# A change to a kernel

A Trainium2 kernel in raw Bass. Each change is traced through the code before it is run; then its result is given, and at the end why.

## The inputs

From the reference program:

~~~python
D_MODEL = 1024
BATCH = 1
SEQ = 128
DEPTH = 1
DEC_BATCH = 1
DEC_SEQ = 256
PAST_LEN = 128
GRID_W = 64
N_HEADS = 16
QK_NOPE_DIM = 64
QK_ROPE_DIM = 32
V_DIM = 64
Q_LORA = 384
KV_LORA = 256
ROPE_BASE = 10000.0
Q_BLOCK = 128
ATTN_SCALE = 1.0 / math.sqrt(QK_NOPE_DIM + QK_ROPE_DIM)
CONV_C = D_MODEL
CONV_K = 31
CONV_PAD = CONV_K // 2
N_EXPERTS = 64
TOP_K = 8
N_GROUPS = 8
TOPK_GROUPS = 4
EXPERT_FF = 256
ROUTED_SCALE = 2.5
EPS = 1e-6
N_MOD = 6
IN_COLS = Q_LORA + KV_LORA + QK_ROPE_DIM + 2 * CONV_C + 2 * D_MODEL
SPLITS = [Q_LORA, Q_LORA + KV_LORA, Q_LORA + KV_LORA + QK_ROPE_DIM,
          Q_LORA + KV_LORA + QK_ROPE_DIM + 2 * CONV_C]
kernel_name = "hybrid_mla_conformer_moe_dit_step"
_drawn_inputs = setup_inputs
def setup_inputs(seed: int = 0) -> dict:
    key = jax.random.key(seed)
    ks = iter(jax.random.split(key, 40))
    def nrm(shape, scale=1.0):
        return jax.random.normal(next(ks), shape, jnp.float32) * scale
    def gain(shape):
        return 1.0 + 0.05 * jax.random.normal(next(ks), shape, jnp.float32)
    L, D = DEPTH, D_MODEL
    return {
        'x_prompt': nrm((BATCH, SEQ, D)),
        'x_sample': nrm((DEC_BATCH, DEC_SEQ, D)),
        'cache_ckv': nrm((DEC_BATCH, L, PAST_LEN, KV_LORA)),
        'cache_krope': nrm((DEC_BATCH, L, PAST_LEN, QK_ROPE_DIM)),
        'c': nrm((DEC_BATCH, D)),
        'c_ctx': nrm((D,)),
        'mod_w': nrm((L, D, N_MOD * D), 0.5 * D ** -0.5),
        'mod_b': nrm((L, N_MOD * D), 0.02),
        'norm1_g': gain((L, D)),
        'w_in': nrm((L, D, IN_COLS), D ** -0.5),
        'q_norm_g': gain((L, Q_LORA)),
        'w_uq': nrm((L, Q_LORA, N_HEADS * (QK_NOPE_DIM + QK_ROPE_DIM)), Q_LORA ** -0.5),
        'kv_norm_g': gain((L, KV_LORA)),
        'w_ukv': nrm((L, KV_LORA, N_HEADS * (QK_NOPE_DIM + V_DIM)), KV_LORA ** -0.5),
        'w_o_attn': nrm((L, N_HEADS * V_DIM, D), (N_HEADS * V_DIM) ** -0.5),
        'conv_w': nrm((L, CONV_K, CONV_C), CONV_K ** -0.5),
        'conv_b': nrm((L, CONV_C), 0.02),
        'conv_ln_g': gain((L, CONV_C)),
        'conv_ln_b': nrm((L, CONV_C), 0.02),
        'w_pw2': nrm((L, CONV_C, D), CONV_C ** -0.5),
        'w_out': nrm((L, D, D), D ** -0.5),
        'norm2_g': gain((L, D)),
        'router_w': nrm((L, D, N_EXPERTS), D ** -0.5),
        'router_bias': nrm((L, N_EXPERTS), 0.01),
        'exp_w_gate': nrm((L, N_EXPERTS, D, EXPERT_FF), D ** -0.5),
        'exp_w_up': nrm((L, N_EXPERTS, D, EXPERT_FF), D ** -0.5),
        'exp_w_down': nrm((L, N_EXPERTS, EXPERT_FF, D), EXPERT_FF ** -0.5),
        'sh_w_gate': nrm((L, D, EXPERT_FF), D ** -0.5),
        'sh_w_up': nrm((L, D, EXPERT_FF), D ** -0.5),
        'sh_w_down': nrm((L, EXPERT_FF, D), EXPERT_FF ** -0.5),
        'final_g': gain((D,)),
    }
def setup_inputs(seed=0):
    import zlib
    import numpy as np
    out = dict(_drawn_inputs(seed))
    spreads = {}
    factors = {'cache_ckv': 3.012,
     'cache_krope': 4.772,
     'q_norm_g': 8.0,
     'conv_b': 4.098,
     'conv_ln_g': 2.872,
     'conv_ln_b': 4.268}
    for name, (base, spread) in spreads.items():
        noise = np.random.default_rng([zlib.crc32(name.encode()), seed]).standard_normal(out[name].shape)
        drawn = base * np.exp(spread * noise) if base else spread * noise
        out[name] = __import__('jax').numpy.asarray(drawn.astype(out[name].dtype))
    for name, factor in factors.items():
        out[name] = (out[name] * factor).astype(out[name].dtype)
    return out
~~~

## The kernel

This version passes the check below. Parts that the changes do not touch are left out, as marked.

~~~python
from contextlib import ExitStack
import concourse.bass as bass
from concourse import mybir
F32 = mybir.dt.float32
F32R = mybir.dt.float32r
I32 = mybir.dt.int32
ALU = mybir.AluOpType
ACT = mybir.ActivationFunctionType
AX = mybir.AxisListType.X
P = 128
D = 1024
KD = D // P
NT = 3
T = NT * P
# ... lines 15 to 22 left out
CW = 400
ZW = CW + CK - 1
NE, FF, TOPK, NG = 64, 256, 8, 8
EPS = 1e-6
# ... lines 27 to 31 left out
UNROLL = 8
NO_TOKEN = 4096
# ... lines 34 to 56 left out
    it = [("mod", b, h) for b in range(4) for h in range(2)]
# ... lines 58 to 108 left out
def hybrid_step(nc, x_prompt, x_sample, cache_ckv, cache_krope, c, c_ctx, mod_w, mod_b, norm1_g, w_in,
# ... lines 110 to 119 left out
    with ExitStack() as ctx:
        base = 16512
        def sb(name, shape, off_kb, dt=F32):
            return nc.alloc_sbuf_tensor_at(name, shape, dt, offset=base + int(off_kb * 1024))
        def sem(name):
            return ctx.enter_context(nc.semaphore(name))
        def dram(name, shape):
            return nc.dram_tensor(name, shape, F32, kind="Internal").ap()
# ... lines 128 to 131 left out
        A = 80
# ... lines 133 to 136 left out
        stat = sb("stat", [P, 64], A + 5)
# ... lines 138 to 185 left out
        g1 = sb("g1", [P, 2, D], A + 89)
        x1 = sb("x1", [P, NT, D], A + 97)
        xt = sb("xt", [P, 2, 512], A + 109)
        g2row = sb("g2row", [P, D], A + 120)
        a2 = sb("a2", [P, 2, D], A + 25)
        b2 = sb("b2", [P, 2, D], A + 33)
        g2 = sb("g2", [P, 2, D], A + 41)
        h2p = sb("h2p", [P, NT, D], A + 53)
        junk2 = sb("junk2", [P, D], A + 113)
        h2h = sb("h2h", [P, KD, T], A + 81, F32R)
        h2l = sb("h2l", [P, KD, T], A + 109, F32R)
        R = A + 9
        pos3 = sb("pos3", [P, NT, NJ], R)
# ... lines 199 to 205 stand in the diff
        rgate = sb("rgate", [P, NT, NE], R + 10)
        rgs = sb("rgs", [P, NT, 16], R + 10.75)
        rgr = sb("rgr", [P, NT, 16], R + 11)
        rt8 = sb("rt8", [P, NT, 8], R + 11.25)
        rk8 = sb("rk8", [P, NT, 8], R + 11.375)
        rgm = sb("rgm", [P, NT, 8], R + 11.5)
        rsum = sb("rsum", [P, NT], R + 11.625)
# ... lines 213 to 216 left out
        shy = sb("shy", [P, NT, D], A + 97)
        raw += [sb(f"raw{i}", [P, IW], A + 25 + 8 * (i - 4)) for i in (4, 5)]
        hi += [sb(f"hi{i}", [P, IW], A + 41 + 8 * (i - 3), F32R) for i in (3, 4, 5)]
        lo += [sb(f"lo{i}", [P, IW], A + 65 + 8 * (i - 3), F32R) for i in (3, 4, 5)]
        xg = [sb(f"xg{i}", [P, D], A + 89 + 4 * i) for i in range(2)]
        xgh = [sb(f"xgh{i}", [P, KD, P], A + 109 + 8 * i, F32R) for i in range(2)]
# ... lines 223 to 247 stand in the diff
            return zb[:, conv_slot(k), 0:CW]
        def swished(k):
            return zh[:, conv_slot(k), 0:T]
        def cst_of(name, rows=P):
            a, b = at[name]
            return con[0:rows, a:b]
        ident, before, ones, iota = (cst_of(n) for n in ("ident", "before", "ones", "iota"))
        cosv = cst_of("cos").rearrange("p (t a f) -> p t a f", t=2, a=2)
        sinv = cst_of("sin").rearrange("p (t a f) -> p t a f", t=2, a=2)
        token = cst_of("token")
# ... lines 258 to 264 left out
        filled = [sem(f"bank_filled{i}") for i in range(8)]
# ... lines 266 to 289 left out
        x1_out = sem("x1_out")
        h2d_out = sem("h2d_out")
        h2h_done, h2l_done = sem("h2h_done"), sem("h2l_done")
        rsc_done, mask_done, rtab_done = sem("rsc_done"), sem("mask_done"), sem("rtab_done")
# ... lines 294 to 296 left out
        ghi_done, glo_done, dhi_done, dlo_done = (
            sem(n) for n in ("ghi_done", "glo_done", "dhi_done", "dlo_done"))
        oh_done, list_filled, list_done = sem("oh_done"), sem("list_filled"), sem("list_done")
        gathered = [sem(f"gathered{i}") for i in range(2)]
        xgz_done = sem("xgz_done")
        xt_filled, xgh_done, xgl_done = sem("xt_filled"), sem("xgh_done"), sem("xgl_done")
        gu_filled, sg_done, hd_done = sem("gu_filled"), sem("sg_done"), sem("hd_done")
        ht_filled, hdh_done, hdl_done = sem("ht_filled"), sem("hdh_done"), sem("hdl_done")
# ... lines 305 to 314 stand in the diff
            ins.then_inc(s, 1)
            eng.wait_ge(s, seq[key])
        def got(eng, g):
            b, n = use[g]
            eng.wait_ge(filled[b], n + 1)
            return psum[b]
        def read_by(g):
            k = g[0]
            n = g[1] if len(g) > 1 else 0
            return {
# ... lines 325 to 340 left out
                "pos": lambda: (rtab_done, 1), "list": lambda: (list_done, n + 1),
# ... lines 342 to 344 left out
        def wait_used(eng, i):
# ... lines 346 to 350 left out
            if kind in ("lat", "uq", "wout"):
                last = (kind, a, 2)
            elif kind in ("gate", "wo", "pw2"):
                last = ({"gate": "gl"}.get(kind, kind), 2 * a + 1)
            else:
                last = {"mod": ("mod", a), "conv": ("cg", a), "uk": ("uk", 7), "uv": ("uv", 3, 1),
# ... lines 357 to 366 left out
        def uses(i, k):
            return i * (UNROLL // 2) + (k // 2 + 1)
        def rounds_of(eng):
            return eng.value_load(rounds_i[0:1, 0:1], min_val=NE // UNROLL - 2, max_val=ROUNDS * NE // UNROLL - 2) + 1
        def in_order(eng, step):
            eng.wait_ge(rtab_done, 1)
            last = rounds_of(eng)
            for k in range(UNROLL):
                step(0, k)
            with eng.Fori(1, last) as i:
                for k in range(UNROLL):
                    step(i, k)
            for k in range(UNROLL + 3):
                step(last, k, left=UNROLL - k)
            return last
        def from_step(j, first):
            return not isinstance(j, int) or j >= first
        def value(eng, v):
            return v if isinstance(v, int) else eng.to_reg(v)
# ... lines 386 to 395 left out
        def cond_of(t):
            return 0 if t == 0 else 1
        block = ctx.enter_context(nc.Block())
        @block.sync
        def _(sp):
# ... lines 401 to 427 left out
            def load(i):
# ... lines 429 to 432 left out
                dst = cut(raw[s], n)
                src = src_of(n)
                if src is not None:
                    sp.dma_start(dst, src.rearrange("(k p) n -> p k n", p=P)).then_inc(raw_in[s], 16)
# ... lines 437 to 448 left out
                elif n[0] == "router":
                    sp.dma_start(dst, router_w[0].rearrange("(p k) n -> p k n", k=KD)).then_inc(raw_in[s], 16)
                elif n[0] == "shgu":
                    for w, src2 in enumerate((sh_w_gate, sh_w_up)):
                        v = src2[0].rearrange("(p k) n -> p k n", k=KD)[:, 4 * n[1]:4 * n[1] + 4, :]
                        sp.dma_start(dst[:, :, FF * w:FF * w + FF], v).then_inc(raw_in[s], 16)
                elif n[0] == "shd":
                    sp.dma_start(dst, sh_w_down[0].rearrange("(p k) n -> p k n", k=2)).then_inc(raw_in[s], 16)
# ... lines 457 to 460 left out
            sp.dma_start(gkv[:, :], kv_norm_g.partition_broadcast(P)).then_inc(small_in, 16)
            sp.dma_start(rbias[:, :], router_bias.partition_broadcast(P)).then_inc(small_in, 16)
            sp.dma_start(lat[:, 3, QL:QL + KVL], cache_ckv[0, 0]).then_inc(small_in, 16)
            sp.dma_start(kr[:, 3 * RD:4 * RD], cache_krope[0, 0]).then_inc(small_in, 16)
            for i in range(4, NI):
# ... lines 466 to 472 left out
                if items[i] == ("wout", 0, 1):
# ... lines 474 to 479 left out
                    sp.dma_start(g2row[:, :], norm2_g.partition_broadcast(P)).then_inc(g2row_in, 16)
# ... lines 481 to 483 left out
            def load_gate_up(i, k):
                j = i * UNROLL + k
                one = expert_of(j)
                for q in range(2):
                    s = 3 * (k % 2) + q
                    if from_step(j, 2):
                        sp.wait_ge(glo_done, 2 * (j - 2) + (q + 1))
# ... lines 491 to 494 left out
            def load_down(i, k):
                j, s = i * UNROLL + k, 3 * (k % 2) + 2
                if from_step(j, 2):
                    sp.wait_ge(dlo_done, j - 1)
                sv = exp_w_down[0, expert_of(j)].rearrange("a (p k) n -> (a p) (k n)", k=2)
                sp.dma_start(raw[s][:, :], sv).then_inc(xraw_in[s], 16)
            def step(i, k, left=99):
# ... lines 502 to 507 left out
            sp.wait_ge(lo_done, NI - 1)
            load_down(0, 0)
            sp.wait_ge(lo_done, NI)
            sp.wait_ge(h2_done, NT)
# ... lines 512 to 549 stand in the diff
            pool.memset(zb[:, :, :], 0.0).then_inc(zpad_done, 1)
            pool.wait_ge(latn_done, 2 * NT)
            pool.dma_start(new_ckv[0, 0], lat[:, 0, QL:QL + KVL]).then_inc(cks_out, 16)
            pool.dma_start(new_krope[0, 0], lat[:, 0, QL + KVL:LATW]).then_inc(cks_out, 16)
            pool.wait_ge(krT_done, 1)
            pool.tensor_copy(kT[ND:HD, 1:H, :], kT[ND:HD, 0:1, :].to_broadcast([RD, H - 1, 512])).then_inc(krep_done, 1)
# ... lines 556 to 558 left out
            pool.dma_start(x1_d, x1[:, :, :]).then_inc(x1_out, 16)
# ... lines 560 to 563 left out
            pool.dma_start(g2_d, g2[:, :, :]).then_inc(spill_out, 16)
            def gather(i, k):
                j = i * UNROLL + k
                listed, turned = value(pool, j + 1), value(pool, j - 1)
                pool.wait_ge(rtab_done, 1)
                pool.wait_ge(list_done, listed)
# ... lines 570 to 585 stand in the diff
                    gather(i, k + 3)
                if from_step(j, 3):
                    scatter(i, k - 3)
            got(pool, ("shgu", 2))
            for u in range(2):
# ... lines 591 to 595 left out
            in_order(pool, step)
        @block.scalar
        def _(act):
# ... lines 599 to 619 left out
            def mod_rows(b, dst):
                g = ("mod", b)
                p = got(act, g)
                act.activation(dst, p[0:4, :], ACT.Copy).then_inc(mod_done, 1)
            for b in range(4):
# ... lines 625 to 627 left out
                if b == 0:
                    act.wait_ge(x_in, 32)
                    for t in range(NT):
                        if t:
                            act.wait_ge(ssq_done, t)
                        act.activation(junk[:, :], x[:, t, :], ACT.Square,
                                       accum_out=stat[:, t:t + 1]).then_inc(ssq_done, 1)
                if b == 1:
                    act.wait_ge(rms_v, 1)
                    act.activation(stat[:, 8:11], stat[:, 4:7], ACT.Sqrt).then_inc(rms_a, 1)
# ... lines 638 to 647 left out
            for t in range(NT):
                act.activation(junk[:, 0:QL], lat[:, t, 0:QL], ACT.Square, accum_out=stat[:, 16 + t:17 + t]).then_inc(ssq_done, 1)
                act.wait_ge(ssq_done, NT + 2 * t + 1)
                act.activation(junk[:, 0:KVL], lat[:, t, QL:QL + KVL], ACT.Square, accum_out=stat[:, 19 + t:20 + t]).then_inc(ssq_done, 1)
                act.wait_ge(ssq_done, NT + 2 * t + 2)
            act.wait_ge(rms_v, 2)
            act.activation(stat[:, 32:38], stat[:, 24:30], ACT.Sqrt).then_inc(rms_a, 1)
# ... lines 655 to 704 left out
            def exps(h):
                for t in range(NT):
# ... lines 707 to 711 left out
                    act.activation(pr[:, h % 3, a:a + w], p[:, 0:w], ACT.Exp, scale=SCALE,
                                   bias=mx[:, h % 2, t:t + 1],
                                   accum_out=mx[:, h % 2, 4 + t:5 + t]).then_inc(exp_done, 1)
# ... lines 715 to 737 left out
            for k in range(KD):
# ... lines 739 to 741 left out
                act.activation(sq[:, k % 2, :], conv_out(k), ACT.Square).then_inc(sq_done, 1)
# ... lines 743 to 761 left out
            def rows_of(v, dst):
                for cc in range(2):
                    for b in range(2):
                        p = got(act, ("bc", v, cc, b))
                        act.activation(dst[:, cc, 512 * b:512 * b + 512], p[:, :], ACT.Copy).then_inc(bc_a, 1)
# ... lines 767 to 771 left out
            for t in range(NT):
# ... lines 773 to 775 left out
                act.activation(junk2[:, :], x1[:, t, :], ACT.Square, accum_out=stat[:, 40 + t:41 + t]).then_inc(ssq2_done, 1)
                act.wait_ge(r2v, t + 1)
                act.activation(stat[:, 48 + t:49 + t], stat[:, 44 + t:45 + t], ACT.Sqrt).then_inc(r2a, 1)
# ... lines 779 to 783 left out
            for t in range(NT):
                p = got(act, ("rt", t))
                act.activation(rsc[:, t, :], p[:, 0:NE], ACT.Sigmoid).then_inc(rsc_done, 1)
# ... lines 787 to 791 left out
            def gate_up_hi(i, k, q):
                j, s = i * UNROLL + k, 3 * (k % 2) + q
                act.wait_ge(xraw_in[s], uses(i, k) * 32)
                if from_step(j, 2):
                    act.wait_ge(gu_filled, j - 1)
                src = raw[s][:, :].rearrange("p (w k n) -> p k w n", w=2, k=4)
                dst = hi[s][:, :].rearrange("p (k w n) -> p k w n", w=2, k=4)
                act.activation(dst, src, ACT.Copy).then_inc(ghi_done, 1)
            def down_hi(i, k):
                j, s = i * UNROLL + k, 3 * (k % 2) + 2
                act.wait_ge(xraw_in[s], uses(i, k) * 16)
                if from_step(j, 2):
                    act.wait_ge(dn_filled, j - 1)
                act.activation(hi[s][:, :], raw[s][:, :], ACT.Copy).then_inc(dhi_done, 1)
            def turn_hi(i, k):
                j = i * UNROLL + k
                act.wait_ge(xt_filled, j + 1)
                if from_step(j, 2):
                    act.wait_ge(gu_filled, j - 1)
# ... lines 811 to 813 left out
            def gate_act(i, k):
                j = i * UNROLL + k
                act.wait_ge(gu_filled, j + 1)
# ... lines 817 to 819 left out
            def hidden_hi(i, k):
                j = i * UNROLL + k
                act.wait_ge(ht_filled, j + 1)
                if from_step(j, 2):
                    act.wait_ge(dn_filled, j - 1)
                act.activation(hdh[k % 2][:, :], psum[4][:, 0:FF], ACT.Copy).then_inc(hdh_done, 1)
            def rows_out(i, k):
                j = i * UNROLL + k
                act.wait_ge(dn_filled, j + 1)
                if from_step(j, 2):
                    act.wait_ge(scattered[k % 2], uses(i, k - 2) * 16)
                act.activation(ys[k % 2][:, 0:512], psum[6][:, :], ACT.Copy)
                act.activation(ys[k % 2][:, 512:D], psum[7][:, :], ACT.Copy).then_inc(ys_done, 1)
            def step(i, k, left=99):
                j = i * UNROLL + k
                if from_step(j, 1) and left >= 0:
                    gate_act(i, k - 1)
                if from_step(j, 2) and left >= -1:
# ... lines 838 to 840 left out
                if from_step(j, 3):
# ... lines 842 to 844 left out
                if from_step(j, 1) and left >= 0:
# ... lines 846 to 853 left out
            act.wait_ge(x1_out, 16)
            act.wait_ge(h2_done, NT)
            for t in range(NT):
                for b in range(2):
                    p = got(act, ("shd", t, b))
                    act.activation(shy[:, t, 512 * b:512 * b + 512], p[:, :], ACT.Copy).then_inc(shy_done, 1)
# ... lines 860 to 874 stand in the diff
        def _(dve):
            def split(i):
                if i >= NI:
                    return
# ... lines 879 to 881 left out
                dve.tensor_tensor(lo[(i - NI) % NHL][:, 0:k * w], raw[(i - NI) % NRAW][:, 0:k * w],
                                  hi[(i - NI) % NHL][:, 0:k * w].bitcast(F32), ALU.subtract).then_inc(lo_done, 1)
            dve.wait_ge(cst_done, 2)
            for cc in range(2):
                dve.tensor_tensor(cst[:, :].rearrange("p (k r) -> p k r", r=4)[:, :, 2 * cc + 1],
                                  silc[:, 8 * cc:8 * cc + 8],
                                  cst[:, :].rearrange("p (k r) -> p k r", r=4)[:, :, 2 * cc].bitcast(F32),
                                  ALU.subtract).then_inc(cst_done, 1)
            split(0)
            split(1)
            for i in range(8):
                split(i + 2)
                if i == 1:
                    dve.wait_ge(ssq_done, NT)
                    dve.tensor_scalar(stat[:, 4:7], stat[:, 0:3], 1.0 / D, EPS, ALU.mult, ALU.add).then_inc(rms_v, 1)
                if i == 3:
                    dve.wait_ge(rms_a, 1)
                    dve.reciprocal(stat[:, 12:15], stat[:, 8:11]).then_inc(rstd_done, 1)
                    dve.wait_ge(rstd_done, 1)
                    for t in range(NT):
                        dve.tensor_scalar(xn[:, t, :], x[:, t, :], stat[:, 12 + t:13 + t], None, ALU.mult).then_inc(xn_done, 1)
# ... lines 903 to 905 left out
            for cc in range(2):
                dve.scalar_tensor_tensor(out=abv[:, 0, cc, :], in0=pv[:, 1, cc, :], scalar=1.0,
                                         in1=vt[:, V_G1:V_G1 + 8], op0=ALU.add, op1=ALU.mult).then_inc(ab1_done, 1)
            dve.tensor_copy(abv[:, 1, :, :], pv[:, 0, :, :]).then_inc(ab1_done, 1)
            dve.wait_ge(ab1_done, 3)
            for k in range(KD):
# ... lines 912 to 918 left out
                if k:
                    dve.wait_ge(fhi_done, k)
                    dve.tensor_tensor(hTl[:, k - 1, :], ftmp[:, (k - 1) % 2, :], hTh[:, k - 1, :].bitcast(F32),
                                      ALU.subtract).then_inc(flo_done, 1)
            dve.wait_ge(fhi_done, KD)
            dve.tensor_tensor(hTl[:, KD - 1, :], ftmp[:, (KD - 1) % 2, :], hTh[:, KD - 1, :].bitcast(F32),
                              ALU.subtract).then_inc(flo_done, 1)
# ... lines 926 to 931 left out
            dve.tensor_scalar(stat[:, 27:30], stat[:, 19:22], 1.0 / KVL, EPS, ALU.mult, ALU.add).then_inc(rms_v, 1)
            dve.wait_ge(rms_a, 2)
            dve.reciprocal(stat[:, 32:38], stat[:, 32:38]).then_inc(rstd_done, 1)
            dve.wait_ge(rstd_done, 2)
            for t in range(NT):
                dve.tensor_scalar(lat[:, t, 0:QL], lat[:, t, 0:QL], stat[:, 32 + t:33 + t], None, ALU.mult).then_inc(latn_done, 1)
                dve.scalar_tensor_tensor(out=lat[:, t, QL:QL + KVL], in0=lat[:, t, QL:QL + KVL],
                                         scalar=stat[:, 35 + t:36 + t], in1=gkv[:, :],
                                         op0=ALU.mult, op1=ALU.mult).then_inc(latn_done, 1)
# ... lines 941 to 959 left out
            def conv_tap(j, k):
                src, dst = zb[:, j + 1, k:k + CW], conv_out(j)
# ... lines 962 to 1055 left out
            for k in range(KD):
                dve.wait_ge(ahi_done, k + 1)
                dve.tensor_tensor(aTl[:, k, :], aT[:, k, :], aTh[:, k, :].bitcast(F32), ALU.subtract).then_inc(alo_done, 1)
            def gated(k):
                p = got(dve, ("wo", k))
                dve.tensor_tensor(m[:, k, :], p[:, 0:T], siga[:, k, :], ALU.mult).then_inc(m_done, 1)
            p = got(dve, ("mean",))
            dve.wait_ge(conv_step, KD * CK)
            for k in range(KD):
                dve.scalar_tensor_tensor(out=conv_out(k), in0=p[:, 0:CW], scalar=-1.0 / D, in1=conv_out(k),
                                         op0=ALU.mult, op1=ALU.add).then_inc(cen_done, 1)
# ... lines 1067 to 1073 left out
            dve.tensor_scalar(sq[:, 0, :], p[:, 0:CW], 1.0 / D, EPS, ALU.mult, ALU.add).then_inc(lnv_done, 1)
            dve.wait_ge(lns_done, 1)
            link(dve, "v", dve.reciprocal(lnr[:, :], sq[:, 1, :]))
            for k in range(KD):
                dve.tensor_tensor(conv_out(k), conv_out(k), lnr[:, :], ALU.mult).then_inc(zn_done, 1)
                if k:
                    dve.wait_ge(znh_done, k)
                    dve.tensor_tensor(znl[:, k - 1, :], zf[:, (k - 1) % 2, :], swished(k - 1).bitcast(F32),
                                      ALU.subtract).then_inc(znl_done, 1)
            dve.wait_ge(znh_done, KD)
            dve.tensor_tensor(znl[:, KD - 1, :], zf[:, (KD - 1) % 2, :], swished(KD - 1).bitcast(F32),
                              ALU.subtract).then_inc(znl_done, 1)
# ... lines 1086 to 1092 left out
            for j in range(4):
                split(item_no[("pw2", j)] + 2)
                for k in (2 * j, 2 * j + 1):
                    p = got(dve, ("pw2", k))
                    link(dve, "v", dve.tensor_tensor(mt[:, k % 2, :], p[:, 0:T], sigc[:, k, :], ALU.mult))
                    dve.tensor_tensor(m[:, k, :], m[:, k, :], mt[:, k % 2, :], ALU.add).then_inc(m_done, 1)
                    dve.wait_ge(mh_done, k + 1)
                    dve.tensor_tensor(ml[:, k, :], m[:, k, :], mh[:, k, :].bitcast(F32), ALU.subtract).then_inc(ml_done, 1)
            dve.wait_ge(g2row_in, 16)
            for cc in range(2):
                for b in range(2):
                    g = ("bc", 4, cc, b)
                    p = got(dve, g)
                    dve.scalar_tensor_tensor(out=a2[:, cc, 512 * b:512 * b + 512], in0=p[:, :], scalar=1.0,
                                             in1=g2row[:, 512 * b:512 * b + 512], op0=ALU.add,
                                             op1=ALU.mult).then_inc(bc_v, 1)
            def normed2(t):
                dve.wait_ge(ssq2_done, t + 1)
                dve.tensor_scalar(stat[:, 44 + t:45 + t], stat[:, 40 + t:41 + t], 1.0 / D, EPS, ALU.mult, ALU.add).then_inc(r2v, 1)
# ... lines 1112 to 1114 left out
                cc = cond_of(t)
# ... lines 1116 to 1119 left out
                dve.tensor_tensor(v, v, b2[:, cc, :].rearrange("t (p c) -> t p c", c=KD), ALU.add).then_inc(h2_done, 1)
            dve.wait_ge(xr_in, 32)
            dve.wait_ge(bc_a, 8)
            for b in range(2):
                split(item_no[("wout", b, 0)] + 2)
                split(item_no[("wout", b, 1)] + 2)
                for t in range(NT):
                    p = got(dve, ("wout", b, t))
                    cols = slice(512 * b, 512 * b + 512)
# ... lines 1129 to 1132 left out
                    dve.tensor_tensor(x1[:, t, cols], x1[:, t, cols], xt[:, u, :], ALU.add).then_inc(x1_done, 1)
# ... lines 1134 to 1136 left out
            for k in range(KD):
                p = got(dve, ("h2T", k))
                dve.wait_ge(h2h_done, k + 1)
                dve.tensor_tensor(h2l[:, k, :], p[:, 0:T], h2h[:, k, :].bitcast(F32), ALU.subtract).then_inc(h2l_done, 1)
            split(item_no[("router",)] + 2)
            dve.wait_ge(rsc_done, NT)
            link(dve, "v", dve.tensor_tensor(rsel[:, :, :], rsc[:, :, :],
                                             rbias[:, :].unsqueeze(1).to_broadcast([P, NT, NE]), ALU.add))
            link(dve, "v", dve.memset(rgs[:, :, :], -2e38))
# ... lines 1146 to 1149 left out
            link(dve, "v", dve.tensor_tensor(rgs[:, :, 0:NG], rg8[:, :, :, 0], rg8[:, :, :, 1], ALU.add))
            for t in range(NT):
                ins = dve.max(rt8[:, t, :], rgs[:, t, :])
            link(dve, "v", ins)
            link(dve, "v", dve.memset(rt8[:, :, 4:8], -2e38))
            for t in range(NT):
                ins = dve.match_replace(rgr[:, t, :], rt8[:, t, :], rgs[:, t, :], -3e38)
            link(dve, "v", ins)
            link(dve, "v", dve.tensor_tensor(rgm[:, :, :], rgr[:, :, 0:NG], rgs[:, :, 0:NG], ALU.is_equal))
            link(dve, "v", dve.tensor_scalar(rgm[:, :, :], rgm[:, :, :], -1e30, None, ALU.mult))
            selv = rsel[:, :, :].rearrange("p t (g e) -> p (t g) e", e=8)
            link(dve, "v", dve.tensor_tensor(selv, selv,
                                             rgm[:, :, :].rearrange("p t g -> p (t g)").unsqueeze(2)
                                             .to_broadcast([P, NT * NG, 8]), ALU.add))
            for t in range(NT):
                ins = dve.max(rk8[:, t, :], rsel[:, t, :])
            link(dve, "v", ins)
            for t in range(NT):
                ins = dve.match_replace(rtmp[:, t, :], rk8[:, t, :], rsel[:, t, :], -3e38)
# ... lines 1169 to 1192 stand in the diff
                ins = dve.scalar_tensor_tensor(out=pos3[:, :, NE * r:NE * r + NE],
                                               in0=p[:, 0:NT * NE].rearrange("p (t e) -> p t e", t=NT),
                                               scalar=float(-P * r), in1=rtmp[:, :, :], op0=ALU.add, op1=ALU.add)
            link(dve, "v", ins)
            def onehot(i, k):
                j = i * UNROLL + k
                one = slice(j, j + 1) if isinstance(j, int) else bass.ds(j, 1)
                if isinstance(j, int) and 2 <= j < 4:
                    got(dve, ("list", j - 2))
                elif from_step(j, 4):
                    dve.wait_ge(list_filled, j - 3)
                dve.tensor_tensor(oh[k % 2][:, :, :], iota.unsqueeze(1).to_broadcast([P, NT, P]),
                                  pos3[:, :, one].to_broadcast([P, NT, P]), ALU.is_equal).then_inc(oh_done, 1)
            def list_of(i, k):
                j = i * UNROLL + k
                if isinstance(j, int) and j < 2:
                    p = got(dve, ("list", j))
                else:
                    dve.wait_ge(list_filled, j - 1)
# ... lines 1212 to 1219 stand in the diff
            link(dve, "v", dve.tensor_scalar(rounds_f[:, 1:2], rounds_f[:, 0:1], float(P), 1.0, ALU.is_gt, ALU.add))
            link(dve, "v", dve.tensor_scalar(rounds_f[:, 2:3], rounds_f[:, 0:1], float(2 * P), None, ALU.is_gt))
            link(dve, "v", dve.tensor_tensor(rounds_f[:, 3:4], rounds_f[:, 1:2], rounds_f[:, 2:3], ALU.add))
            dve.tensor_scalar(rounds_i[:, :], rounds_f[:, 3:4], float(NE // UNROLL), -2.0, ALU.mult, ALU.add).then_inc(rtab_done, 1)
            for t in range(NT):
# ... lines 1225 to 1227 left out
                dve.tensor_tensor(shh[:, t, :], p[:, FF:2 * FF], shs[:, t, :], ALU.mult).then_inc(shh_done, 1)
# ... lines 1229 to 1231 left out
            for t in range(NT):
# ... lines 1233 to 1235 left out
                dve.tensor_tensor(shTl[:, t, :], p[:, 0:FF], shTh[:, t, :].bitcast(F32),
                                  ALU.subtract).then_inc(shTl_done, 1)
            def gate_up_lo(i, k, q):
# ... lines 1239 to 1242 left out
                dve.tensor_tensor(l, src, h.bitcast(F32), ALU.subtract).then_inc(glo_done, 1)
            def down_lo(i, k):
                j, s = i * UNROLL + k, 3 * (k % 2) + 2
                dve.wait_ge(dhi_done, j + 1)
                dve.tensor_tensor(lo[s][:, :], raw[s][:, :], hi[s][:, :].bitcast(F32), ALU.subtract).then_inc(dlo_done, 1)
            def turn_lo(i, k):
                j = i * UNROLL + k
                for b in range(2):
                    dve.wait_ge(xgh_done, 2 * j + (b + 1))
                    dve.tensor_tensor(xgl[k % 2][:, 4 * b:4 * b + 4, :],
                                      psum[2 + b][:, :].rearrange("p (k n) -> p k n", k=4),
                                      xgh[k % 2][:, 4 * b:4 * b + 4, :].bitcast(F32), ALU.subtract).then_inc(xgl_done, 1)
            def hidden(i, k):
# ... lines 1256 to 1259 left out
                dve.scalar_tensor_tensor(out=hd[k % 2][:, :], in0=psum[k % 2][:, FF:2 * FF],
                                         scalar=gsl[:, k % UNROLL:k % UNROLL + 1], in1=sg[:, :],
                                         op0=ALU.mult, op1=ALU.mult).then_inc(hd_done, 1)
            def hidden_lo(i, k):
                j = i * UNROLL + k
                dve.wait_ge(hdh_done, j + 1)
                dve.tensor_tensor(hdl[k % 2][:, :], psum[4][:, 0:FF], hdh[k % 2][:, :].bitcast(F32),
                                  ALU.subtract).then_inc(hdl_done, 1)
            def step(i, k, left=99):
                j = i * UNROLL + k
                if from_step(j, 1) and left >= 0:
                    hidden(i, k - 1)
                if from_step(j, 2) and left >= -1:
# ... lines 1273 to 1281 left out
                if from_step(j, 1) and left >= 0:
                    down_lo(i, k - 1)
                if left > 1:
                    gate_up_lo(i, k + 1, 1)
            gate_up_lo(0, 0, 0)
            gate_up_lo(0, 0, 1)
            onehot(0, 2)
            onehot(0, 3)
# ... lines 1290 to 1327 stand in the diff
            order = iter(groups)
            def begin(g):
                assert next(order) == g, g
                b, n = use[g]
                if n:
                    pe.wait_ge(*read_by(groups[8 * (n - 1) + b]))
                return psum[b]
            def end(g, ins):
                ins.then_inc(filled[use[g][0]], 1)
            def mm3(out, ah, al, bh, bl, first, last):
                pe.matmul(out, ah, bh, start=first, stop=False)
                pe.matmul(out, ah, bl, start=False, stop=False)
                return pe.matmul(out, al, bh, start=False, stop=last)
# ... lines 1341 to 1590 left out
            for t in range(NT + 1):
                cols = p[:, NE * t:NE * t + NE]
                earlier = range(min(t, NT))
# ... lines 1594 to 1679 left out
            def step(i, k, left=99):
# ... lines 1681 to 1716 left out
~~~

## The check

Each version is built for the chip and then run in the instruction-level simulator with its race detector on. The run must end, and the outputs must be finite and agree with the reference within bounds. A version can fail by a data race, a semaphore race, a deadlock, NaN or inf, wrong values, a read of memory that it has not written, or a refusal by the build. The simulator fills memory that was never written with NaN and refuses most reads of bytes that still belong to an earlier tile.

## Change 1, to the kernel above

~~~diff
--- before.py
+++ after.py
@@ -199,7 +199,6 @@
         vals = sb("vals", [P, NT, 4, NE], R + 2.25, F32R)
         rsc = sb("rsc", [P, NT, NE], R + 5.25)
         rsel = sb("rsel", [P, NT, NE], R + 6)
-        rrk = sb("rrk", [P, NT, NE], R + 6.75)
         rg8 = sb("rg8", [P, NT, NG, 8], R + 7.5)
         rtmp = sb("rtmp", [P, NT, NE], R + 8.5)
         rmsk = sb("rmsk", [P, NT, NE], R + 9.25)
@@ -223,25 +222,23 @@
         xgl = [sb(f"xgl{i}", [P, KD, P], A + 113 + 8 * i, F32R) for i in range(2)]
         ys = [sb(f"ys{i}", [P, D], A + 97 + 4 * i) for i in range(2)]
         oh = [sb(f"oh{i}", [P, NT, P], R + 5.25 + 1.5 * i, F32R) for i in range(2)]
-        ixt = sb("ixt", [P, UNROLL, 2], R + 8.25, I32)
+        ixt = sb("ixt", [P, UNROLL], R + 8.25, I32)
         gsl = sb("gsl", [P, UNROLL], R + 8.375)
         sg = sb("sg", [P, FF], R + 9)
         hd = [sb(f"hd{i}", [P, FF], R + 10 + i) for i in range(2)]
         hdh = [sb(f"hdh{i}", [P, FF], R + 12 + i, F32R) for i in range(2)]
         hdl = [sb(f"hdl{i}", [P, FF], R + 14 + i, F32R) for i in range(2)]
-        slots = [sb(f"slots{i}", [P, TOPK + 1, 512], A + 9 + 18 * i) for i in range(4)]
-        tx = [sb(f"tx{i}", [P, D], A + 81 + 4 * i) for i in range(2)]
-        tg = sb("tg", [P, 2, D], A + 89)
-        tsum = [sb(f"tsum{i}", [P, D], A + 97 + 4 * i) for i in range(2)]
+        tx = sb("tx", [P, NT, D], 0)
+        tg = sb("tg", [P, 2, D], 16)
+        ta = sb("ta", [P, NT, D], 32)
+        tout = sb("tout", [P, NT, D], 44)
+        tjunk = sb("tjunk", [P, D], A + 97)
         fgr = sb("fgr", [P, D], A + 105)
-        tjunk = sb("tjunk", [P, 512], A + 109)
-        tout = [sb(f"tout{i}", [P, D], A + 113 + 4 * i) for i in range(2)]
         sig_d = dram("sig_d", [16, P, T])
         h2_d = dram("h2_d", [T, D])
         x1_d = dram("x1_d", [P, NT, D])
         g2_d = dram("g2_d", [P, 2, D])
-        y_d = dram("y_d", [T * TOPK, D])
-        sh_d = dram("sh_d", [P, NT, D])
+        acc_d = dram("acc_d", [T, D])
         def conv_slot(k):
             return (0, KD + 1)[k] if k < 2 else k - 1
         def conv_out(k):
@@ -305,10 +302,9 @@
         dn_filled, ys_done = sem("dn_filled"), sem("ys_done")
         scattered = [sem(f"scattered{i}") for i in range(2)]
         sh_out = sem("sh_out")
-        slots_in, tx_in, tail_in = [sem(f"slots_in{i}") for i in range(4)], [sem(f"tx_in{i}") for i in range(2)], sem("tail_in")
-        tsum_done, t2_done, tss_done, trv, tra, y_done = (
-            sem(n) for n in ("tsum_done", "t2_done", "tss_done", "trv", "tra", "y_done"))
-        y_out = [sem(f"y_out{i}") for i in range(2)]
+        tx_in, tg_in, fgr_in, acc_in = (sem(n) for n in ("tx_in", "tg_in", "fgr_in", "acc_in"))
+        t2_done, tss_done, trv, tra, y_done = (sem(n) for n in ("t2_done", "tss_done", "trv", "tra", "y_done"))
+        y_out = sem("y_out")
         def link(eng, key, ins):
             s = {"a": act_seq, "v": dve_seq, "p": pool_seq}[key]
             seq[key] += 1
@@ -512,38 +508,29 @@
             load_gate_up(0, 1)
             load_gate_up(0, 2)
             sp.wait_ge(shy_done, 2 * NT)
-            sp.dma_start(sh_d, shy[:, :, :]).then_inc(sh_out, 16)
+            sp.dma_start(acc_d.rearrange("(t p) d -> p t d", p=P), shy[:, :, :]).then_inc(sh_out, 16)
             last = in_order(sp, step)
-            N = value(sp, last * UNROLL + UNROLL)
+            N, even = value(sp, last * UNROLL + UNROLL), value(sp, last * UNROLL + UNROLL - 1)
+            even2 = value(sp, (last * UNROLL + UNROLL - 1) * 2)
             sent = value(sp, (last * UNROLL + UNROLL) * 8)
             sp.wait_ge(rtab_done, 1)
-            sp.wait_ge(dn_filled, N)
-            sp.wait_ge(ys_done, N)
+            sp.wait_ge(x1_out, 16)
+            sp.wait_ge(sh_out, 16)
+            sp.dma_start(fgr[:, :], final_g.rearrange("(a n) -> a n", a=1).partition_broadcast(P)).then_inc(fgr_in, 16)
+            sp.wait_ge(glo_done, even2)
+            sp.dma_start(tx[:, :, :], x1_d).then_inc(tx_in, 16)
+            sp.wait_ge(dlo_done, even)
+            sp.dma_start(tg[:, :, :], g2_d).then_inc(tg_in, 16)
+            sp.wait_ge(gu_filled, N)
             for u in range(2):
                 sp.wait_ge(scattered[u], sent)
-            sp.wait_ge(sh_out, 16)
-            sp.wait_ge(x1_out, 16)
-            rows = y_d.rearrange("(t k) d -> t k d", k=TOPK)
-            for n in range(2 * NT):
-                t, b = n // 2, n % 2
-                if n >= 4:
-                    sp.wait_ge(tsum_done, n - 3)
-                sp.dma_start(slots[n % 4][:, 0:TOPK, :],
-                             rows[t * P:(t + 1) * P, :, 512 * b:512 * b + 512]).then_inc(slots_in[n % 4], 16)
-                sp.dma_start(slots[n % 4][:, TOPK, :], sh_d[:, t, 512 * b:512 * b + 512]).then_inc(slots_in[n % 4], 16)
-                if n == 0:
-                    sp.dma_start(tg[:, :, :], g2_d).then_inc(tail_in, 16)
-                    sp.dma_start(fgr[:, :], final_g.rearrange("(a n) -> a n", a=1).partition_broadcast(P)).then_inc(tail_in, 16)
-                if b == 0:
-                    if t >= 2:
-                        sp.wait_ge(t2_done, 2 * (t - 1))
-                    sp.dma_start(tx[t % 2][:, :], x1_d[:, t, :]).then_inc(tx_in[t % 2], 16)
+            for t in range(NT):
+                sp.dma_start(ta[:, t, :], acc_d[t * P:(t + 1) * P, :]).then_inc(acc_in, 16)
             for t in range(NT):
                 sp.wait_ge(y_done, t + 1)
                 dst = y_prompt[0] if t == 0 else y_sample[0, (t - 1) * P:t * P, :]
-                sp.dma_start(dst, tout[t % 2][:, :]).then_inc(y_out[t % 2], 16)
-            for u in range(2):
-                sp.wait_ge(y_out[u], 16 * ((NT + 1 - u) // 2))
+                sp.dma_start(dst, tout[:, t, :]).then_inc(y_out, 16)
+            sp.wait_ge(y_out, 16 * NT)
             sp.wait_ge(cks_out, 32)
         @block.gpsimd
         def _(pool):
@@ -570,16 +557,20 @@
                 if from_step(j, 2):
                     pool.wait_ge(xt_filled, turned)
                 pool.indirect_dma_start(xg[k % 2][:, :], None, h2_d,
-                                        bass.IndirectOffsetOnAxis(ap=ixt[:, k % UNROLL, 0:1], axis=0),
+                                        bass.IndirectOffsetOnAxis(ap=ixt[:, k % UNROLL:k % UNROLL + 1], axis=0),
                                         bounds_check=T - 1, oob_is_err=False).then_inc(gathered[k % 2], 16)
             def scatter(i, k):
                 j = i * UNROLL + k
                 filled = value(pool, j + 1)
                 pool.wait_ge(rtab_done, 1)
                 pool.wait_ge(ys_done, filled)
-                pool.indirect_dma_start(y_d, bass.IndirectOffsetOnAxis(ap=ixt[:, k % UNROLL, 1:2], axis=0),
-                                        ys[k % 2][:, :], None,
-                                        bounds_check=TOPK * T - 1, oob_is_err=False).then_inc(scattered[k % 2], 16)
+                if from_step(j, 1):
+                    pool.wait_ge(scattered[(k - 1) % 2], value(pool, uses(i, k - 1) * 16))
+                else:
+                    pool.wait_ge(sh_out, 16)
+                pool.indirect_dma_start(acc_d, bass.IndirectOffsetOnAxis(ap=ixt[:, k % UNROLL:k % UNROLL + 1], axis=0),
+                                        ys[k % 2][:, :], None, compute_op=ALU.add,
+                                        bounds_check=T - 1, oob_is_err=False).then_inc(scattered[k % 2], 16)
             def step(i, k, left=99):
                 j = i * UNROLL + k
                 if left > 3:
@@ -860,15 +851,15 @@
             turn_hi(0, 0)
             act.wait_ge(spill_out, 16)
             act.wait_ge(sh_out, 16)
-            in_order(act, step)
-            for t in range(NT):
-                for b in range(2):
-                    n = 2 * t + b
-                    act.wait_ge(t2_done, n + 1)
-                    if n:
-                        act.wait_ge(tss_done, n)
-                    act.activation(tjunk[:, :], tsum[t % 2][:, 512 * b:512 * b + 512], ACT.Square,
-                                   accum_out=stat[:, 16 + n:17 + n]).then_inc(tss_done, 1)
+            last = in_order(act, step)
+            act.wait_ge(rtab_done, 1)
+            for u in range(2):
+                act.wait_ge(scattered[u], value(act, (last * UNROLL + UNROLL) * 8))
+            for t in range(NT):
+                act.wait_ge(t2_done, t + 1)
+                if t:
+                    act.wait_ge(tss_done, t)
+                act.activation(tjunk[:, :], ta[:, t, :], ACT.Square, accum_out=stat[:, 16 + t:17 + t]).then_inc(tss_done, 1)
                 act.wait_ge(trv, t + 1)
                 act.activation(stat[:, 60 + t:61 + t], stat[:, 57 + t:58 + t], ACT.Sqrt).then_inc(tra, 1)
         @block.vector
@@ -1169,24 +1160,18 @@
             link(dve, "v", ins)
             dve.tensor_tensor(rmsk[:, :, :], rtmp[:, :, :], rsel[:, :, :], ALU.not_equal).then_inc(mask_done, 1)
             dve.wait_ge(mask_done, 1)
-            for t in range(NT):
-                ins = dve.tensor_tensor_scan(rrk[:, t, :], ones[:, 0:NE], rmsk[:, t, :], 0.0, ALU.mult, ALU.add)
-            link(dve, "v", ins)
-            link(dve, "v", dve.tensor_tensor(rrk[:, :, :], rrk[:, :, :], rmsk[:, :, :], ALU.subtract))
-            link(dve, "v", dve.tensor_scalar(rgs[:, :, 0], token, float(TOPK), -float(NO_TOKEN), ALU.mult, ALU.add))
-            link(dve, "v", dve.tensor_scalar(rgs[:, :, 1], token, -float(NO_TOKEN), None, ALU.add))
-            per_token = [rgs[:, :, v:v + 1].to_broadcast([P, NT, NE]) for v in range(2)]
-            dve.tensor_tensor(vals[:, :, 1, :], rrk[:, :, :], per_token[0], ALU.add)
+            link(dve, "v", dve.tensor_scalar(rgs[:, :, 0], token, -float(NO_TOKEN), None, ALU.add))
             dve.tensor_scalar(rtmp[:, :, :], rmsk[:, :, :], 0.0, None, ALU.mult)
             link(dve, "v", dve.tensor_tensor(rsc[:, :, :], rsc[:, :, :], rmsk[:, :, :], ALU.mult))
-            dve.tensor_tensor(vals[:, :, 0, :], rtmp[:, :, :], per_token[1], ALU.add)
+            dve.tensor_tensor(vals[:, :, 0, :], rtmp[:, :, :], rgs[:, :, 0:1].to_broadcast([P, NT, NE]), ALU.add)
+            dve.tensor_copy(vals[:, :, 3, :], rtmp[:, :, :])
             link(dve, "v", dve.tensor_reduce(rsum[:, :], rsc[:, :, :], AX, ALU.add))
             link(dve, "v", dve.reciprocal(rsum[:, :], rsum[:, :]))
             link(dve, "v", dve.scalar_tensor_tensor(out=rgate[:, :, :], in0=rsc[:, :, :], scalar=2.5,
                                                     in1=rsum[:, :].unsqueeze(2).to_broadcast([P, NT, NE]),
                                                     op0=ALU.mult, op1=ALU.mult))
-            link(dve, "v", dve.tensor_copy(vals[:, :, 2, :], rgate[:, :, :]))
-            dve.tensor_tensor(vals[:, :, 3, :], rgate[:, :, :], vals[:, :, 2, :].bitcast(F32), ALU.subtract)
+            link(dve, "v", dve.tensor_copy(vals[:, :, 1, :], rgate[:, :, :]))
+            dve.tensor_tensor(vals[:, :, 2, :], rgate[:, :, :], vals[:, :, 1, :].bitcast(F32), ALU.subtract)
             link(dve, "v", dve.tensor_scalar(rtmp[:, :, :], rmsk[:, :, :], -1000.0, 1000.0, ALU.mult, ALU.add))
             p = got(dve, ("pos",))
             for r in range(ROUNDS):
@@ -1212,8 +1197,8 @@
                     p = psum[5]
                 if from_step(j, UNROLL):
                     dve.wait_ge(scattered[k % 2], uses(i, k - UNROLL) * 16)
-                dve.tensor_scalar(ixt[:, k % UNROLL, :], p[:, 0:2], float(NO_TOKEN), None, ALU.add)
-                dve.tensor_reduce(gsl[:, k % UNROLL:k % UNROLL + 1], p[:, 2:4], AX, ALU.add).then_inc(list_done, 1)
+                dve.tensor_scalar(ixt[:, k % UNROLL:k % UNROLL + 1], p[:, 0:1], float(NO_TOKEN), None, ALU.add)
+                dve.tensor_reduce(gsl[:, k % UNROLL:k % UNROLL + 1], p[:, 1:3], AX, ALU.add).then_inc(list_done, 1)
             onehot(0, 0)
             onehot(0, 1)
             link(dve, "v", dve.tensor_reduce(rounds_f[:, 0:1], p[:, NT * NE:(NT + 1) * NE], AX, ALU.max))
@@ -1290,38 +1275,24 @@
             turn_lo(0, 0)
             list_of(0, 2)
             in_order(dve, step)
-            def summed(n):
-                t, b = n // 2, n % 2
-                cols, cc, sl = slice(512 * b, 512 * b + 512), cond_of(t), slots[n % 4]
-                ts = tsum[t % 2][:, cols]
-                dve.wait_ge(slots_in[n % 4], 32 * (n // 4 + 1))
-                if n >= 4:
-                    dve.wait_ge(tss_done, n - 3)
-                    dve.wait_ge(y_done, t - 1)
-                for w in (4, 2):
-                    link(dve, "v", dve.tensor_tensor(sl[:, 0:w, :], sl[:, 0:w, :], sl[:, w:2 * w, :], ALU.add))
-                link(dve, "v", dve.tensor_tensor(ts, sl[:, 0, :], sl[:, 1, :], ALU.add))
-                dve.tensor_tensor(ts, ts, sl[:, TOPK, :], ALU.add).then_inc(tsum_done, 1)
-                dve.wait_ge(tsum_done, n + 1)
-                dve.wait_ge(tail_in, 32)
-                link(dve, "v", dve.tensor_tensor(ts, ts, tg[:, cc, cols], ALU.mult))
-                dve.wait_ge(tx_in[t % 2], 16 * (t // 2 + 1))
-                dve.tensor_tensor(ts, ts, tx[t % 2][:, cols], ALU.add).then_inc(t2_done, 1)
+            def summed(t):
+                dve.wait_ge(acc_in, 16 * (t + 1))
+                link(dve, "v", dve.tensor_tensor(ta[:, t, :], ta[:, t, :], tg[:, cond_of(t), :], ALU.mult))
+                dve.tensor_tensor(ta[:, t, :], ta[:, t, :], tx[:, t, :], ALU.add).then_inc(t2_done, 1)
             def normed(t):
-                dve.wait_ge(tss_done, 2 * t + 2)
-                link(dve, "v", dve.tensor_tensor(stat[:, 54 + t:55 + t], stat[:, 16 + 2 * t:17 + 2 * t],
-                                                 stat[:, 17 + 2 * t:18 + 2 * t], ALU.add))
-                dve.tensor_scalar(stat[:, 57 + t:58 + t], stat[:, 54 + t:55 + t], 1.0 / D, EPS, ALU.mult, ALU.add).then_inc(trv, 1)
+                dve.wait_ge(tss_done, t + 1)
+                dve.tensor_scalar(stat[:, 57 + t:58 + t], stat[:, 16 + t:17 + t], 1.0 / D, EPS, ALU.mult, ALU.add).then_inc(trv, 1)
                 dve.wait_ge(tra, t + 1)
                 link(dve, "v", dve.reciprocal(stat[:, 60 + t:61 + t], stat[:, 60 + t:61 + t]))
-                if t >= 2:
-                    dve.wait_ge(y_out[t % 2], 16 * (t // 2))
-                dve.scalar_tensor_tensor(out=tout[t % 2][:, :], in0=tsum[t % 2][:, :], scalar=stat[:, 60 + t:61 + t],
+                dve.scalar_tensor_tensor(out=tout[:, t, :], in0=ta[:, t, :], scalar=stat[:, 60 + t:61 + t],
                                          in1=fgr[:, :], op0=ALU.mult, op1=ALU.mult).then_inc(y_done, 1)
-            for n in range(2 * NT):
-                summed(n)
-                if n >= 2 and n % 2 == 0:
-                    normed(n // 2 - 1)
+            dve.wait_ge(fgr_in, 16)
+            dve.wait_ge(tx_in, 16)
+            dve.wait_ge(tg_in, 16)
+            for t in range(NT):
+                summed(t)
+                if t:
+                    normed(t - 1)
             normed(NT - 1)
         @block.tensor
         def _(pe):
~~~

### Trace

1. Hunks in order.
 - SBUF: `rrk` goes; `ixt` shrinks to `[P, UNROLL]`; `slots`, the paired `tx`, `tsum` and `tout` are replaced by `tx` at 0, `tg` at 16, `ta` at 32, `tout` at 44 and `tjunk` at A+97.
 - DRAM: `acc_d [T, D]` replaces `y_d` and `sh_d`.
 - Semaphores: single `tx_in`, `tg_in`, `fgr_in`, `acc_in`, `y_out`.
 - Sync engine: the tail loads are re-sequenced.
 - GpSimd: the gather index is one column; the scatter becomes an accumulating add into `acc_d`, chained.
 - Scalar: waits on `scattered`, then squares `ta`.
 - Vector: routing values are renumbered; the tail is rewritten per `t`.

2. Routing columns. Is every column of `vals` still written, and read at the right place? Column 0 is `token - 4096`, column 1 the rounded gate, column 2 its residue, column 3 a copy of `rtmp`, which is zero. `list_of` reads `p[:, 0:1]` plus 4096 and sums `p[:, 1:3]`, which matches. An empty list row gives 0 + 4096, above `T - 1 = 383`, so `bounds_check` drops it. `rtmp` is written before the linked `rsc` product, whose wait precedes both readers on the in-order Vector queue. `rgs[:, :, 0]` is linked before its use. The columns agree.

3. Accumulating scatter. The Trainium skill's DMA page says an accumulate reads its destination and writes it later with nothing held between, so each must wait for the earlier one. Step j = 0 waits `sh_out` 16, which covers the shared-expert rows. Step j = 1 waits `scattered[0]` at `uses(0, 0)*16 = 16`. Step j = 2 waits `scattered[1]` at 16. For i = 1, k = 0 the wait is `scattered[1]` at `uses(1, -1)*16 = (4 + 0)*16 = 64`, and odd steps 1, 3, 5, 7 make 64. For k = -3 (j = 5 when i = 1), the wait is `scattered[0]` at `uses(1, -4)*16 = (4 - 1)*16 = 48`: even steps 0, 2, 4 give 48. Each scatter therefore follows the whole of the previous one. A token occurs at most once in one expert's list, so no index within bounds repeats within one DMA. Accumulate from GpSimd is the legal route, and the data is fp32.

4. Tail space. Do the new tiles land on live bytes? `raw[0..3]`, `hi[0..2]` and `lo[0..2]` are placed in lines left out; ten 8 KiB tiles would fill exactly the 80 KiB below A. On that reading `tx` (0 to 12) lies on `raw[0]` and `raw[1]`, `tg` (16 to 24) on `raw[2]`, `ta` (32 to 44) on `hi[0]` and half of `hi[1]`, `tout` (44 to 56) on the rest of `hi[1]` and on `hi[2]`. With N steps, the last even one is N-2. `even2 = 2(N-1)` on `glo_done` covers steps 0 to N-2, two increments each, so `raw[0]` and `raw[1]` are finished. `dlo_done` at N-1 covers the down load of N-2. `gu_filled` at N covers the gate/up matmuls. `scattered` at `8N` per parity equals N/2 scatters of 16, which follow `ys_done` and so the down matmuls that read `hi[2]`. The visible waits fit that placement.

5. `fgr` at A+105 to A+109 lies on the last row of `shy` and of `x1`. The sync engine waits `sh_out` 16 and `x1_out` 16 first. `ys` ends at A+105 and `xgh` begins at A+109. `tjunk` lies on `ys[0]`; the scalar engine waits both `scattered` totals before writing it. No overlap remains open.

6. Tail loads of `tx`, `tg` and `fgr`. One DMA increments each of `tx_in`, `tg_in` and `fgr_in`, and the vector engine waits 16 on each. Each wait demands the whole of one DMA.

7. Loads of `ta`. The sync engine runs `for t in range(NT)` with
 `sp.dma_start(ta[:, t, :], acc_d[...]).then_inc(acc_in, 16)`.
 No wait stands between the three issues, so t = 0, 1, 2 are in flight together on one semaphore. The vector engine runs `dve.wait_ge(acc_in, 16 * (t + 1))`: 16, then 32, then 48. Can 16 be reached before `ta[:, 0, :]` has landed? Each DMA adds its 16 as separate increments of 1 from up to 16 engines. With 15 engines of t = 0 done and one engine of t = 1 done, the count is 16, and one engine's share of t = 0 is still missing.

8. Does issue from one queue close that? The DMA page says completion is not FIFO per issuing engine, and that two DMAs in flight on one semaphore let "sem ≥ 16·(k+1)" pass before DMA k has landed. It calls for one semaphore per in-flight slot. The waits of 16 and 32 are both met by a mix of increments; only 48 is a total. The next instruction, `tensor_tensor(ta[:, t, :], ta[:, t, :], tg...)`, reads and overwrites bytes that a DMA may still be writing. No other wait on the vector engine between the three loads and `summed(0)` covers them. The removed code used four `slots_in` semaphores and waited for `32 * (n // 4 + 1)`, the total of both loads into that slot, with the `tsum_done` wait before reuse. That protection went with the block.

9. Remaining places. `y_out` takes three DMAs, but its only wait is 48, the total. `tss_done`, `trv`, `tra`, `t2_done` and `y_done` each have one producing engine, in order. `summed` links its multiply before the add. `normed(t)` reads `stat[:, 16 + t]` after `tss_done` t+1, so it needs no partial sums. `sent`, `even` and `even2` match totals that are reached, so no hang appears.

10. Weighing. The accumulating scatter is fully chained and the overlaid tiles are covered by their waits. The remaining fault is `acc_in`: intermediate thresholds on a semaphore that three unordered DMAs increment. It exists on every schedule, since nothing separates the issues. The matching data hazard on `ta` is its consequence, while the ambiguous wait itself is met first. The forecast is a semaphore race at `acc_in`.

Verdict before the run: it fails with a semaphore race (chance of passing: 13 in 100).

### Result

The version failed with a semaphore race.

~~~text
SemaphoreRace: DVE (I-5079) waits for semaphore $235 acc_in >= 16, which can be met by SP (I-843) (incremented it to 16) and also by SP (I-845) (incremented it to 48): on hardware the wait may pass after either.
~~~

## Trying a fix

Steps 7 and 8 found this: `acc_in` >= 16 on DVE (I-5079) can be met by SP's I-843 or I-845, whose increments reach 16 and 48. Each `ta` load needs its own count. One semaphore per `t` supplies it without making `summed(0)` wait for all three.

~~~diff
--- before.py
+++ after.py
@@ -303,5 +303,6 @@
         scattered = [sem(f"scattered{i}") for i in range(2)]
         sh_out = sem("sh_out")
-        tx_in, tg_in, fgr_in, acc_in = (sem(n) for n in ("tx_in", "tg_in", "fgr_in", "acc_in"))
+        tx_in, tg_in, fgr_in = (sem(n) for n in ("tx_in", "tg_in", "fgr_in"))
+        acc_in = [sem(f"acc_in{t}") for t in range(NT)]
         t2_done, tss_done, trv, tra, y_done = (sem(n) for n in ("t2_done", "tss_done", "trv", "tra", "y_done"))
         y_out = sem("y_out")
@@ -526,5 +527,5 @@
                 sp.wait_ge(scattered[u], sent)
             for t in range(NT):
-                sp.dma_start(ta[:, t, :], acc_d[t * P:(t + 1) * P, :]).then_inc(acc_in, 16)
+                sp.dma_start(ta[:, t, :], acc_d[t * P:(t + 1) * P, :]).then_inc(acc_in[t], 16)
             for t in range(NT):
                 sp.wait_ge(y_done, t + 1)
@@ -1277,5 +1278,5 @@
             in_order(dve, step)
             def summed(t):
-                dve.wait_ge(acc_in, 16 * (t + 1))
+                dve.wait_ge(acc_in[t], 16)
                 link(dve, "v", dve.tensor_tensor(ta[:, t, :], ta[:, t, :], tg[:, cond_of(t), :], ALU.mult))
                 dve.tensor_tensor(ta[:, t, :], ta[:, t, :], tx[:, t, :], ALU.add).then_inc(t2_done, 1)
~~~

Each `acc_in[t]` receives exactly one DMA, so its wait for 16 demands that whole load and no other load can fill the count. The patch adds two semaphores, while change 1 removed more than that from the passing version, so the semaphore limit is likely kept. `y_out` is waited on only at its total of 48. The remaining risk is a second fault in the overlaid tail tiles or the scatter chain; the printed waits appear to cover both. Chance of passing: 88 in 100.

The patched version passed the check.

The run confirms that three `acc_in[t]` semaphores, each counted to 16 by one load, clear the race and that no second fault stops the check; the patched version was not run on a chip. The patch cures the fault and gives up nothing of change 1: all three `ta` loads are still issued without a wait between them, at the cost of two more semaphores. No other printed place needs the same repair.

## Why change 1 failed

The rule is from the Trainium skill's DMA page: a transfer's 16 is a sum of increments from engines that finish independently, and one queue does not order completions. Before the change, four `slots_in` semaphores and the `tsum_done` wait before reuse gave each `slots_in` wait a total.

On a chip the outputs could be wrong: the multiply may read and overwrite a row still being written, and that page reports stale reads on trn2 from this pattern.

The trace in hindsight. The forecast was right. Steps 7 and 8 decided it, and both hold. The message confirms the first threshold. Recounted, `uses(1, -1)*16` is 64, `uses(1, -4)*16` is 48, `even2` is 2(N-1) and `sent` is 8N, all as written. Step 4 rests on left-out placements of `raw`, `hi` and `lo`, which it says. The patched version keeps the overlay and the chained accumulate and passes, so their doubts close as far as the simulator can tell. The trace named no separate second fault; the hazard on `ta` goes with the same repair.

To carry over. When a change replaces per-slot semaphores by one shared by several DMAs in flight with no wait between their issues, check every wait below the total of those that can have been issued by then: it does not prove that any particular one of them is complete, even when one queue issued them all.
